# A change to a kernel

A Trainium2 kernel in raw Bass. Each change is traced through the code before it is run; then its result is given, and at the end why.

## The inputs

From the reference program:

~~~python
D_MODEL = 1024
BATCH = 1
SEQ = 256
DEPTH = 1
GRID_W = 64
CTX_LEN = 256
S5_WIDTH = 512
S5_GROUP = 16
S5_GROUPS = S5_WIDTH // S5_GROUP
S5_STATE = 64
SGU_WIDTH = 512
SGU_GROUPS = 8
SGU_GROUP_DIM = SGU_WIDTH // SGU_GROUPS
CHUNK = 128
FFN_HIDDEN = 2816
CONV_K = 3
N_BRANCH = 2
IN_WIDTH = S5_WIDTH + 2 * SGU_WIDTH + N_BRANCH * D_MODEL
N_MOD = 6
EPS = 1e-6
DT_MIN = 1e-3
DT_MAX = 1e-1
kernel_name = 'hybrid_s5_sgu_convffn_block'
~~~

The reference program's inputs, by name, type and shape:

~~~text
x: float32 [1, 256, 1024]
c: float32 [1, 1024]
ctx: float32 [1, 256, 1024]
c_ctx: float32 [1024]
w_ada: float32 [1, 1024, 6144]
b_ada: float32 [1, 6144]
g_mix: float32 [1, 1024]
w_in: float32 [1, 1024, 3584]
s5_a_re: float32 [1, 2, 32, 64]
s5_a_im: float32 [1, 2, 32, 64]
s5_log_step: float32 [1, 2, 32]
s5_b_re: float32 [1, 2, 32, 64, 16]
s5_b_im: float32 [1, 2, 32, 64, 16]
s5_c_re: float32 [1, 2, 32, 16, 64]
s5_c_im: float32 [1, 2, 32, 16, 64]
s5_d: float32 [1, 512]
s5_w_glu: float32 [1, 512, 512]
s5_b_glu: float32 [1, 512]
sgu_ln_g: float32 [1, 512]
sgu_ln_b: float32 [1, 512]
sgu_w: float32 [1, 8, 128, 128]
sgu_b: float32 [1, 8, 128]
w_proj_a: float32 [1, 512, 1024]
w_proj_b: float32 [1, 512, 1024]
b_gate: float32 [1, 2048]
w_out: float32 [1, 1024, 1024]
g_ffn: float32 [1, 1024]
w_up: float32 [1, 1024, 5632]
conv_w: float32 [1, 3, 3, 5632]
conv_b: float32 [1, 5632]
w_down: float32 [1, 2816, 1024]
g_final: float32 [1024]
~~~

## The kernel

This version passes the check below. Parts that the changes do not touch are left out, as marked.

~~~python
from contextlib import ExitStack
import numpy as np
import concourse.bass as bass
from concourse import mybir
F32 = mybir.dt.float32
ALU = mybir.AluOpType
ACT = mybir.ActivationFunctionType
P = 128
D = 1024
KD = D // P
TOK = 256
GRID_W = 64
GRID_H = TOK // GRID_W
S5W = 512
# ... lines 15 to 20 stand in the diff
FFN = 2816
KF = FFN // P
NMOD = 6
EPS = 1e-6
TWO_PI = 2.0 * np.pi
ROUND_MAGIC = 12582912.0
RING = 4
# ... lines 28 to 34 stand in the diff
UNITS = U_OUT + 8
BLK = 8
USLOTS = 11
UP_ROUNDS = KF // USLOTS
# ... lines 39 to 45 stand in the diff
DP = 2 * PAIRS
S5RAW = DP * 2 + DP * H * 4
def build(nc, x_t, ctx_t, pk, s5raw, log_step, early_w, ring_w, up_w, ln, sgu_w, sgu_b, out):
    with ExitStack() as ctx:
        def sb(name, n):
            return ctx.enter_context(nc.sbuf_tensor(name, [P, n], F32))
        def sem(name):
            return ctx.enter_context(nc.semaphore(name))
        bank = [ctx.enter_context(nc.psum_tensor(f"bank{i}", [P, 512], F32)) for i in range(8)]
# ... lines 55 to 58 left out
        ca = ca_region.rearrange("p (r c e h) -> p r c e h", r=2, c=DP, e=T + 1)
# ... lines 60 to 62 left out
        m_toep = m_region.rearrange("p (g m) -> p g m", g=G)
# ... lines 64 to 67 left out
        e_chunk = e_region.rearrange("p (s c) -> p s c", s=2 * CH)
        up_ring = s5_region[:, 0:USLOTS * UNIT].rearrange("p (s n) -> p s n", s=USLOTS)
        x_region = sb("x_region", KD * TOK)
        x_sb = x_region[:, :].rearrange("p (k t) -> p k t", k=KD)
        carry = x_region[:, :].rearrange("p (c s) -> p c s", c=2 * DP)
# ... lines 73 to 79 stand in the diff
        conv = ctx_region[:, 1024:2048].rearrange("p (b n) -> p b n", b=2)
        h_all = sb("h_all", KD * 2 * TOK)[:, :].rearrange("p (k t) -> p k t", k=KD)
        h_x = h_all[:, :, TOK:2 * TOK]
        merged = h_x
# ... lines 84 to 86 left out
        u_x = sb("u_x", 1024)
        y_gelu = u_x[:, :].rearrange("p (m t) -> p m t", m=KS)
        ring_region = sb("ring_region", RING * UNIT)
        ring = ring_region[:, :].rearrange("p (s n) -> p s n", s=RING)
# ... lines 91 to 95 left out
        merge_tmp = sb("merge_tmp", 2 * TOK)[:, :].rearrange("p (b t) -> p b t", b=2)
# ... lines 97 to 99 left out
        squares = z_region[:, 1024:2048].rearrange("p (b n) -> p b n", b=2)
        y_b = z_u
        wide_same, wide_cross = z_region[:, 1024:1536], z_region[:, 1536:2048]
        y_a = z_region[:, 1024:2048].rearrange("p (m t) -> p m t", m=KS)
        entering = merge_tmp.rearrange("p b t -> p (b t)")[:, 0:(BLK - 1) * 2 * DP].rearrange("p (b c) -> p b c", c=2 * DP)
# ... lines 105 to 111 stand in the diff
        scale2 = sb("scale2", KD)
        ones = sb("ones", P)
        ident = sb("ident", P)
        power = sb("power", 2 * (T + 1) * DP)[:, :].rearrange("p (r e c) -> p r e c", r=2, e=T + 1)
        a_raw = sb("a_raw", 3 * DP)
# ... lines 117 to 119 left out
        k_sb = m_region[:, 0:KS * LAGS * H]
        def par(name):
            a, b = _PK[name]
            return pk_sb[:, a:b]
        early = [gate_region[:, k * UNIT:(k + 1) * UNIT] for k in range(2)] + \
# ... lines 125 to 131 stand in the diff
        s_unit = sem("unit_multiplied")
        s_up = [sem(f"up_loaded{i}") for i in range(USLOTS)]
        s_up_used = sem("up_used")
        s_const, s_pad = sem("constants_set"), sem("pad_zeroed")
        s_sq, s_sq_used = sem("squares_ready"), sem("squares_used")
# ... lines 137 to 142 stand in the diff
        s_wsrc, s_tr, s_win = sem("w_src_ready"), sem("transposed"), sem("w_in_evacuated")
        s_ux = sem("u_x_copied")
        s_bpad, s_ca = sem("b_pad_ready"), sem("ca_ready")
        s_u_ps, s_uf, s_u_out, s_uchunk = sem("u_in_psum"), sem("u_feat_ready"), sem("u_stored"), sem("u_chunk_loaded")
        s_z = sem("z_ready")
        s_v_ps, s_v, s_vn = sem("v_in_psum"), sem("v_gelu_ready"), sem("v_normed")
        s_ln = sem("gating_params_loaded")
        s_sgu_ps, s_yb = sem("sgu_in_psum"), sem("y_b_ready")
        s_k_ps, s_k, s_k_out, s_m = sem("k_in_psum"), sem("k_evacuated"), sem("k_stored"), sem("m_loaded")
# ... lines 152 to 158 stand in the diff
        s_xr = sem("x_reloaded")
        s_x1 = sem("x1_ready")
        s_norm2, s_h2 = sem("normed2_ready"), sem("h2_ready")
        s_up_ps, s_upsb, s_conv = sem("up_in_psum"), sem("up_evacuated"), sem("conv_tap")
        s_silu, s_act = sem("silu_ready"), sem("ffn_act_ready")
        s_dn_ps, s_x2, s_fin, s_stored = sem("down_in_psum"), sem("x2_ready"), sem("final_ready"), sem("out_stored")
        s_dve = sem("dve_chain")
        s_pool = sem("pool_chain")
        s_lnvar, s_lnstd = sem("ln_variance_ready"), sem("ln_deviation_ready")
# ... lines 168 to 171 left out
        def ring_ready(pe, u):
            pe.wait_ge(s_ring[u % RING], 16 * (u // RING + 1))
        @block.sync
        def _(sp):
# ... lines 176 to 187 left out
            with sp.Fori(2, full) as i:
                for s in range(RING):
                    sp.wait_ge(s_unit, i * RING + (s - RING + 1))
                    sp.dma_start(ring[:, s, :], ring_w[bass.ds(i * RING + s, 1)].rearrange("a p n -> p (a n)")).then_inc(s_ring[s], 16)
            for u in range(full * RING, UNITS):
                sp.wait_ge(s_unit, u - RING + 1)
                sp.dma_start(ring[:, u % RING, :], ring_w[u]).then_inc(s_ring[u % RING], 16)
            sp.wait_ge(s_y8_ps, 2)
            for s in range(USLOTS):
                sp.dma_start(up_ring[:, s, :], up_w[s]).then_inc(s_up[s], 16)
            with sp.Fori(1, UP_ROUNDS + 1) as r:
                for s in range(USLOTS):
                    sp.wait_ge(s_up_used, r * USLOTS + (s - USLOTS + 1))
                    sp.dma_start(up_ring[:, s, :], up_w[bass.ds(r * USLOTS + s, 1)].rearrange("a p n -> p (a n)")).then_inc(s_up[s], 16)
            for m in range(KD):
                sp.wait_ge(s_fin, m + 1)
                sp.dma_start(out[:, m, :], x_sb[:, m, :]).then_inc(s_stored, 16)
            sp.wait_ge(s_stored, 16 * KD)
# ... lines 206 to 211 stand in the diff
                               pattern=[[-1, P]], channel_multiplier=1).then_inc(s_const, 1)
            pool.memset(b_pad, 0.0).then_inc(s_pad, 1)
            pool.dma_start(sgu_b_sb[0:64, :, :], sgu_b[0:1].partition_broadcast(64)).then_inc(s_ln, 16)
            pool.dma_start(sgu_b_sb[64:128, :, :], sgu_b[1:2].partition_broadcast(64)).then_inc(s_ln, 16)
            pool.wait_ge(s_unit, U_V)
            pool.dma_start(ln_sb, ln.partition_broadcast(P)).then_inc(s_ln, 16)
            pool.dma_start(sgu_w_sb, sgu_w).then_inc(s_ln, 16)
            pool.wait_ge(s_y8_ps, 2)
            pool.dma_start(x_region[:, :], x_t).then_inc(s_xr, 16)
            pool.sem_inc(s_act, 2)
            with pool.Fori(0, KF // 2) as i:
                for b in range(2):
                    pool.wait_ge(s_silu, i * 2 + (b + 1))
                    pool.tensor_tensor(ffn_act[:, bass.ds(i * 2 + b, 1), :].rearrange("p a t -> p (a t)"), silu_sb[:, b, :],
                                       conv[:, b, TOK:2 * TOK], ALU.mult).then_inc(s_act, 1)
        @block.tensor
        def _(pe):
# ... lines 229 to 251 stand in the diff
                    if k == 0 and m % 2 == 0:
                        ring_ready(pe, U_INU + m // 2)
                    mx = pe.matmul(bank[m][:, :], ring[:, U_INU + m // 2, ((m % 2) * KD + k) * P:((m % 2) * KD + k + 1) * P],
# ... lines 255 to 265 stand in the diff
                for r in range(2):
                    pe.wait_ge(s_wsrc, 2 * d + r + 1)
                    for q0 in range(0, PAIRS, 4):
                        if job >= 2:
                            pe.wait_ge(s_win, job - 1)
                        for q in range(4):
                            mx = pe.transpose(bank[4 + job % 2][:, q * P:(q + 1) * P],
                                              w_src[:, d, r, q0 + q].rearrange("p t h -> p (t h)"), ident[:, :])
                        mx.then_inc(s_tr, 1)
                        job += 1
            n_tr = job
            pe.wait_ge(s_mod1, KD)
            for half in range(2):
                u = U_V + half
                ring_ready(pe, u)
                for c in range(2):
                    for kk in range(KD // 2):
                        k = half * (KD // 2) + kk
                        mx = pe.matmul(bank[6 + c][:, :], h_x[:, k, c * P:(c + 1) * P], ring[:, u % RING, kk * 512:(kk + 1) * 512],
# ... lines 285 to 289 left out
            for i in range(2):
                u = U_ZU + i
                ring_ready(pe, u)
                for mm in range(2):
                    for k in range(KD):
                        mx = pe.matmul(bank[4 + i][:, mm * TOK:(mm + 1) * TOK], ring[:, u % RING, (mm * KD + k) * P:(mm * KD + k + 1) * P],
# ... lines 296 to 300 left out
            for q in range(PAIRS):
                m, row = q // 4, 32 * (q % 4)
                base = (m % 2) * LAGS * H
                for d, e0, j0 in ((1, 1, 0), (0, 0, T - 1)):
                    for r in range(2):
                        mx = pe.matmul(bank[6 + m // 2][row:row + 32, base + j0 * H:base + (j0 + T) * H],
# ... lines 307 to 312 left out
            for job in range(8):
# ... lines 314 to 318 left out
                for q in range(q0, q0 + 8):
                    for g2 in range(2):
# ... lines 321 to 323 left out
                        mx = pe.matmul(bank[job % 4][g2 * N:(g2 + 1) * N, (q - q0) * 2 * CH:(q - q0 + 1) * 2 * CH],
                                       w_in_s5[:, d, r, q, g2 * N:(g2 + 1) * N], rhs, start=True, stop=True)
                mx.then_inc(s_e_ps, 1)
# ... lines 327 to 329 left out
            for j in range(4):
                for g2 in range(2):
                    for c in range(2):
                        mx = pe.matmul(bank[6 + j // 2][g2 * 64:(g2 + 1) * 64, (j % 2) * TOK + c * P:(j % 2) * TOK + (c + 1) * P],
                                       v_tok[:, c, (2 * j + g2) * 64:(2 * j + g2 + 1) * 64], sgu_w_sb[:, j, g2 * P:(g2 + 1) * P],
# ... lines 335 to 365 stand in the diff
                gates_and_modulation(i)
# ... lines 367 to 384 stand in the diff
            pe.wait_ge(s_yb, 4)
            for m in range(KS):
                for k in range(KS):
                    mx = pe.matmul(bank[(2, 6)[m // 2]][:, (m % 2) * TOK:(m % 2 + 1) * TOK],
                                   ring[:, U_GLU % RING, (m * KS + k) * P:(m * KS + k + 1) * P], y_gelu[:, k, :],
                                   start=(k == 0), stop=(k == KS - 1))
# ... lines 391 to 406 stand in the diff
                for half, (u, src) in enumerate(((ub, y_b), (ua, y_a))):
                    if m == 0 and half == 1:
                        pe.wait_ge(s_ya, KS)
                    for k in range(KS):
                        mx = pe.matmul(dst[:, (1 - half) * TOK:(2 - half) * TOK], ring[:, u % RING, ((m % 4) * KS + k) * P:((m % 4) * KS + k + 1) * P],
                                       src[:, k, :], start=(k == 0), stop=(k == KS - 1))
# ... lines 413 to 425 stand in the diff
                    pe.wait_ge(s_mg, KD)
                for mm in range(2):
                    for k in range(KD):
# ... lines 429 to 434 stand in the diff
                          stop=(k == KD - 1)).then_inc(s_sq_used, 1)
            pe.wait_ge(s_h2, KD)
            with pe.Fori(0, UP_ROUNDS) as r:
                for s in range(USLOTS):
                    pe.wait_ge(s_up[s], r * 16 + 16)
                    pe.wait_ge(s_upsb, r * USLOTS + max(1, s - 1))
                    for half in range(2):
                        for k in range(KD):
                            mx = pe.matmul(bank[s % 3][:, half * TOK:(half + 1) * TOK], up_ring[:, s, (half * KD + k) * P:(half * KD + k + 1) * P],
                                           h2[:, k, :], start=(k == 0), stop=(k == KD - 1))
                    mx.then_inc(s_up_used, 1)
            pe.wait_ge(s_h2, KD)
            for k in range(KF):
# ... lines 448 to 451 left out
                for m in range(KD):
                    mx = pe.matmul(bank[4 + m // 2][:, (m % 2) * TOK:(m % 2 + 1) * TOK],
                                   up_ring[:, s, (k % 2) * D + m * P:(k % 2) * D + (m + 1) * P], ffn_act[:, k, :],
                                   start=(k == 0 and m % 2 == 0), stop=(k == KF - 1), skip_group_check=True)
                    if k == KF - 1 and m % 2 == 1:
                        mx.then_inc(s_dn_ps, 1)
            for k in range(KD):
                pe.wait_ge(s_sq, 2 * KD + k + 1)
                pe.matmul(bank[3][:, 0:TOK], ones[:, :], squares[:, k % 2, 0:TOK], start=(k == 0),
                          stop=(k == KD - 1)).then_inc(s_sq_used, 1)
        @block.scalar
        def _(act):
            act.sem_inc(s_gate, 1)
            act.sem_inc(s_upsb, 1)
            act.dma_start(pk_sb[:, :], pk).then_inc(s_pk, 16)
            act.dma_start(a_raw[:, 0:2 * DP], s5raw[:, 0:2 * DP]).then_inc(s_raw, 16)
            for g2 in range(2):
# ... lines 469 to 474 stand in the diff
            act.activation(small[:, 2 * DP:3 * DP], small[:, DP:2 * DP], ACT.Exp).then_inc(s_trig, 1)
            act.wait_ge(s_trig_in, 2)
# ... lines 477 to 499 stand in the diff
                act.wait_ge(s_uf, m + 1)
                act.dma_start(u_dram[m].rearrange("p t c -> p (t c)"), u_feat[:, m, :, :].rearrange("p t c -> p (t c)")).then_inc(s_u_out, 16)
            act.wait_ge(s_ada_ps, KD)
            job = 0
            for d in range(2):
                for r in range(2):
                    for q0 in range(0, PAIRS, 4):
                        act.wait_ge(s_tr, job + 1)
                        act.activation(w_in_s5[:, d, r, q0:q0 + 4, :].rearrange("p q m -> p (q m)"), bank[4 + job % 2][:, :],
                                       ACT.Copy).then_inc(s_win, 1)
                        job += 1
                        if job == 4:
                            act.wait_ge(s_u_out, 16 * KS)
                            for tau in range(T):
                                act.dma_start(u_chunk[tau * H:(tau + 1) * H, :, :],
                                              u_dram[:, :, tau, :].rearrange("m (g h) c -> h (m g) c", h=H)).then_inc(s_uchunk, 16)
# ... lines 516 to 521 left out
            for c in range(2):
                act.wait_ge(s_lnvar, c + 1)
                act.activation(bn[:, 18 + c:19 + c], bn[:, 16 + c:17 + c], ACT.Sqrt).then_inc(s_lnstd, 1)
            for b in range(2):
                act.wait_ge(s_k_ps, b + 1)
                act.activation(k_sb[:, 2 * b * LAGS * H:(2 * b + 2) * LAGS * H], bank[6 + b][:, 0:2 * LAGS * H], ACT.Copy).then_inc(s_k, 1)
            act.wait_ge(s_k, 2)
            act.dma_start(k_dram[:].rearrange("m p n -> p m n"), k_sb[:, :].rearrange("p (m n) -> p m n", m=KS)).then_inc(s_k_out, 16)
            for job in range(8):
# ... lines 531 to 533 left out
                act.activation(e_chunk[:, :, col:col + 8].rearrange("p s c -> p c s"), bank[job % 4][:, :].rearrange("p (c s) -> p c s", c=8),
                               ACT.Copy).then_inc(s_e, 1)
            act.wait_ge(s_k_out, 16)
            for tau in range(T):
                act.dma_start(m_toep[tau * H:(tau + 1) * H, :, :],
                              k_dram[:, :, (T - 1 - tau) * H:(2 * T - 1 - tau) * H].rearrange("m (g h) n -> h (m g) n", h=H)).then_inc(s_m, 16)
            act.wait_ge(s_ux, 1)
# ... lines 541 to 546 stand in the diff
                                       ACT.Sigmoid, bias=par("b_gate")[:, bass.ds(m, 1)]).then_inc(s_gate, 1)
            with act.Fori(0, PART1) as i:
# ... lines 549 to 570 stand in the diff
                    act.wait_ge(s_sq_used, KD + k - 1)
                act.activation(squares[:, k % 2, 0:TOK], x_sb[:, k, :], ACT.Square).then_inc(s_sq, 1)
            act.wait_ge(s_sq_used, 2 * KD)
            act.activation(rstd[:, 0:TOK], bank[6][:, 0:TOK], ACT.Sqrt, scale=1.0 / D, bias=EPS).then_inc(s_std, 1)
            act.wait_ge(s_scale2, 1)
            for k in range(KD):
                act.wait_ge(s_norm2, k + 1)
                act.activation(h2[:, k, :], h2[:, k, :], ACT.Identity, scale=scale2[:, k:k + 1],
                               bias=mod2[:, KD + k:KD + k + 1]).then_inc(s_h2, 1)
            for j in range(KF + 1):
                if j < KF:
# ... lines 582 to 584 left out
                    act.activation(up_sb[:, j % 2, :], bank[(j % USLOTS) % 3][:, :], ACT.Copy).then_inc(s_upsb, 1)
# ... lines 586 to 595 left out
            act.wait_ge(s_sq_used, 3 * KD)
            act.activation(rstd[:, 0:TOK], bank[3][:, 0:TOK], ACT.Sqrt, scale=1.0 / D, bias=EPS).then_inc(s_std, 1)
        @block.vector
        def _(dve):
            count = [0]
            def mark(ins):
                count[0] += 1
                ins.then_inc(s_dve, 1)
            def settle():
                dve.wait_ge(s_dve, count[0])
            def tt(o, a, b, op):
                mark(dve.tensor_tensor(o, a, b, op))
            def ts(o, a, s1, s2, op0, op1=None):
                mark(dve.tensor_scalar(o, a, s1, s2, op0, op1) if op1 is not None else dve.tensor_scalar(o, a, s1, None, op0))
            def col(i):
                return small[:, i * DP:(i + 1) * DP]
# ... lines 612 to 617 stand in the diff
            tt(phase, aim, dt, ALU.mult)
            settle()
            ts(turns, phase, 1.0 / TWO_PI, None, ALU.mult)
            settle()
            ts(t0, turns, ROUND_MAGIC, ROUND_MAGIC, ALU.add, ALU.subtract)
            rest, parts = TWO_PI, []
            for _ in range(3):
                e = np.floor(np.log2(rest))
                part = np.floor(rest / 2.0 ** (e - 7)) * 2.0 ** (e - 7)
# ... lines 627 to 695 left out
            def w_source(d, r):
# ... lines 697 to 703 left out
                dve.tensor_tensor(w_src[:, d, r], w_src[:, d, r], s_big, ALU.add if r else ALU.subtract).then_inc(s_wsrc, 1)
                dve.wait_ge(s_wsrc, 2 * d + r + 1)
            dve.wait_ge(s_pad, 1)
            for g2 in range(2):
                rows = slice(g2 * N, (g2 + 1) * N)
                for r in range(2):
                    ins = dve.tensor_copy(b_pad[rows, r, :, g2, :], b_bar[rows, r])
                    if (g2, r) == (1, 1):
                        ins.then_inc(s_bpad, 1)
# ... lines 713 to 715 left out
            dve.wait_ge(s_std, 1)
            mark(dve.reciprocal(rstd[:, :], rstd[:, :]))
            settle()
# ... lines 719 to 726 stand in the diff
                if k % 2 == 1:
                    w_source(k // 4, (k // 2) % 2)
            dve.wait_ge(s_tr, 16)
            E1 = T + 1
# ... lines 731 to 803 left out
            enter = entering.rearrange("p b (r c) -> p b r c", r=2)
# ... lines 805 to 808 left out
            for b in range(1, BLK - 1):
                tt(n_s, q8, enter[:, b - 1], ALU.mult)
                tt(n_c[:, ::-1, :], cross[:, BLK - 1], enter[:, b - 1], ALU.mult)
                dve.wait_ge(s_dve, count[0] - 1)
# ... lines 813 to 817 left out
            first = 2 * CH // BLK // 2
            carry4 = carry.rearrange("p (r c) s -> p r c s", r=2)
            qj = power[:, 0, 0:NJ, :].rearrange("p j c -> p c j").unsqueeze(1).broadcast_to([P, 2, DP, NJ])
            xj = cross[:, 0:NJ].rearrange("p j r c -> p r c j")
            for b in range(CH // BLK):
                h_in = enter[:, first + b - 1].unsqueeze(3).broadcast_to([P, 2, DP, NJ])
# ... lines 824 to 842 stand in the diff
                    dve.wait_ge(s_z, 2)
                t = merge_tmp[:, j % 2, :]
                tt(t.rearrange("p (c q) -> p c q", c=2), bank[6 + j // 2][:, (j % 2) * TOK:(j % 2 + 1) * TOK].rearrange("p (c q) -> p c q", c=2),
                   sgu_b_sb[:, j, :].unsqueeze(1).broadcast_to([P, 2, P]), ALU.add)
# ... lines 847 to 864 stand in the diff
                tt(t[1], src[:, TOK:2 * TOK], gates[:, KD + m, :], ALU.mult)
                settle()
                dve.tensor_tensor(merged[:, m, :], t[0], t[1], ALU.add).then_inc(s_mg, 1)
                dve.wait_ge(s_mg, m + 1)
            dve.wait_ge(s_xr, 16)
# ... lines 870 to 876 stand in the diff
                    dve.scalar_tensor_tensor(out=scale2[:, :], in0=mod2[:, 2 * KD:3 * KD], scalar=1.0, in1=par("g_ffn"), op0=ALU.add,
                                             op1=ALU.mult).then_inc(s_scale2, 1)
                dve.wait_ge(s_unit, U_OUT + 2 * (m // 2) + 2)
                dve.scalar_tensor_tensor(out=x_sb[:, m, :], in0=bank[OUT_BANK[m // 2]][:, (m % 2) * TOK:(m % 2 + 1) * TOK], scalar=mod2[:, m:m + 1],
                                         in1=x_sb[:, m, :], op0=ALU.mult, op1=ALU.add).then_inc(s_x1, 1)
            dve.wait_ge(s_x1, KD)
            dve.wait_ge(s_std, 2)
            mark(dve.reciprocal(rstd[:, 0:TOK], rstd[:, 0:TOK]))
            settle()
            for k in range(KD):
                dve.tensor_tensor(h2[:, k, :], x_sb[:, k, :], rstd[:, 0:TOK], ALU.mult).then_inc(s_norm2, 1)
            taps = [(dy, dx) for dy in (-1, 0, 1) for dx in (-1, 0, 1) if (dy, dx) != (0, 0)]
            cw = par("conv_w").rearrange("p (m k) -> p m k", k=9)
            with dve.Fori(0, KF // 2) as i:
                for b in range(2):
# ... lines 892 to 895 left out
                    dst = [conv[:, b, half * TOK:(half + 1) * TOK] for half in range(2)]
                    tile = [bass.ds(i * 2 + (b + KF * half), 1) for half in range(2)]
                    for half in range(2):
                        dve.tensor_scalar(dst[half], src[half], cw[:, tile[half], 4], par("conv_b")[:, tile[half]],
                                          ALU.mult, ALU.add).then_inc(s_conv, 1)
# ... lines 901 to 930 left out
def kernel(**inputs):
    import concourse.bacc as bacc
    from concourse.bass_utils import run_bass_kernel_spmd
    a = {k: np.asarray(v) for k, v in inputs.items()}
    w_in, w_ada, w_up = a["w_in"][0], a["w_ada"][0], a["w_up"][0]
    ada1 = _tiles(w_ada[:, :2 * D].reshape(D, 2, KD, P).transpose(0, 2, 1, 3).reshape(D, 2 * D), 2)
    ada = _tiles(w_ada[:, 2 * D:], 2)
# ... lines 938 to 953 stand in the diff
    c_re, c_im = (a[n][0].transpose(0, 1, 3, 2) for n in ("s5_c_re", "s5_c_im"))
    s5raw = np.concatenate([per_state(v) for v in (a["s5_a_re"][0], a["s5_a_im"][0], a["s5_b_re"][0], a["s5_b_im"][0], c_re, c_im)], axis=1)
    log_step = a["s5_log_step"][0].reshape(2, PAIRS, 2).transpose(2, 0, 1).reshape(2, DP)
# ... lines 957 to 972 left out
~~~

## The check

Each version is built for the chip and then run in the instruction-level simulator with its race detector on. The run must end, and the outputs must be finite and agree with the reference within bounds. A version can fail by a data race, a semaphore race, a deadlock, NaN or inf, wrong values, a read of memory that it has not written, or a refusal by the build. The simulator fills memory that was never written with NaN and refuses most reads of bytes that still belong to an earlier tile.

## Change 1, to the kernel above

~~~diff
--- before.py
+++ after.py
@@ -15,6 +15,8 @@
 KS = S5W // P
 G, H, N = 32, 16, 64
 PAIRS = G // 2
+CT = 32
+NCT = P // CT
 T = 8
 CH = TOK // T
 LAGS = 2 * T - 1
@@ -28,7 +30,7 @@
 UNIT = 2048
 U_INU, U_ADA1, U_V, U_ZU, U_LOOP = 0, 2, 4, 6, 8
 LOOPS = 4
-PART1 = 3
+PART1, PART2 = 2, 1
 U_GLU = U_LOOP + 4 * LOOPS
 U_PROJ = U_GLU + 1
 U_OUT = U_PROJ + 8
@@ -39,7 +41,7 @@
 _PK = {}
 _at = 0
 for _name, _w in [("c", KD), ("c_ctx", KD), ("b_ada", NMOD * KD), ("g_mix", KD), ("g_ffn", KD), ("g_final", KD),
-                  ("b_gate", 2 * KD), ("b_glu", KS), ("s5_d", KS), ("conv_b", 2 * KF), ("conv_w", 2 * KF * 9)]:
+                  ("b_gate", 2 * KD), ("b_glu", KS), ("s5_d", KS), ("conv_b", 2 * KF), ("pick", 2), ("conv_w", 2 * KF * 9)]:
     _PK[_name] = (_at, _at + _w)
     _at += _w
 PKW = _at
@@ -73,7 +75,7 @@
         ctx_region = sb("ctx_region", KD * TOK)
         ctx_sb = ctx_region[:, :].rearrange("p (k t) -> p k t", k=KD)
         u_chunk = ctx_region[:, :].rearrange("p (g c) -> p g c", g=G)
-        y_chunk = ctx_region[:, 0:1024]
+        y_tok = ctx_region[:, 0:1024]
         y_feat = ctx_region[:, 1024:2048].rearrange("p (m t c) -> p m t c", m=KS, t=T)
         glu_gate = ctx_region[:, 0:1024].rearrange("p (m t) -> p m t", m=KS)
         up_sb = ctx_region[:, 0:1024].rearrange("p (b n) -> p b n", b=2)
@@ -105,7 +107,10 @@
         sgu_b_sb = sb("sgu_b_sb", 512)[:, :].rearrange("p (j q) -> p j q", j=4)
         rstd = sb("rstd", 512)
         pk_sb = sb("pk_sb", PKW)
-        c_silu = sb("c_silu", 2 * KD)[:, :].rearrange("p (k v) -> p k v", k=KD)
+        c_pad = sb("c_pad", KD * CT)[:, :].rearrange("p (k v) -> p k v", k=KD)
+        c_silu = c_pad[:, :, 0:2]
+        rows1 = merge_tmp
+        rows2 = rstd[:, :].rearrange("p (b t) -> p b t", b=2)
         mod1 = sb("mod1", 4 * KD)[:, :].rearrange("p (k a v) -> p k a v", a=2, v=2)
         scale1 = sb("scale1", 2 * KD)[:, :].rearrange("p (k v) -> p k v", v=2)
         mod2 = sb("mod2", 4 * KD)
@@ -125,7 +130,6 @@
                 [s5_region[:, k * UNIT:(k + 1) * UNIT] for k in range(4)] + [ring[:, 2, :], ring[:, 3, :]]
         u_dram = nc.dram_tensor("u_scratch", [KS, P, T, 2 * CH], F32)
         k_dram = nc.dram_tensor("k_scratch", [KS, P, LAGS * H], F32)
-        y_dram = nc.dram_tensor("y_scratch", [KS, P, T, CH], F32)
         s_pk, s_raw, s_x, s_ctx = sem("pk_loaded"), sem("s5_raw_loaded"), sem("x_loaded"), sem("ctx_loaded")
         s_ls = sem("log_step_loaded")
         s_ring = [sem(f"ring_loaded{i}") for i in range(RING)]
@@ -137,6 +141,9 @@
         s_stat, s_std, s_rstd = sem("stat_summed"), sem("std_ready"), sem("rstd_ready")
         s_csilu = sem("c_silu_ready")
         s_early = [sem(f"early_unit_loaded{k}") for k in range(6)]
+        s_cpad = sem("c_pad_zeroed")
+        s_sqx = sem("squares_of_x_ready")
+        s_rows, s_pick = sem("modulation_rows_ready"), sem("modulation_in_psum")
         s_ada_ps, s_mod1, s_scale1 = sem("ada_in_psum"), sem("mod1_ready"), sem("scale1_ready")
         s_norm, s_h = sem("normed_ready"), sem("h_ready")
         s_trig_in, s_trig = sem("trig_args_ready"), sem("act_exp_sin_done")
@@ -152,7 +159,7 @@
         s_e_ps, s_e, s_scan = sem("e_in_psum"), sem("e_evacuated"), sem("scan_step")
         s_gate = sem("gate_ready")
         s_mod2, s_scale2 = sem("mod2_ready"), sem("scale2_ready")
-        s_y8_ps, s_y8, s_y_out, s_yf = sem("y_chunk_in_psum"), sem("y_chunk_ready"), sem("y_stored"), sem("y_feat_loaded")
+        s_y8_ps, s_y8, s_y_tr = sem("y_by_chunk_in_psum"), sem("y_by_chunk_ready"), sem("y_transposed")
         s_y, s_ygelu = sem("y_with_skip_ready"), sem("y_gelu_ready")
         s_glu_ps, s_glu, s_ya = sem("glu_in_psum"), sem("glu_gate_ready"), sem("y_a_ready")
         s_pr_ps, s_mg = sem("proj_in_psum"), sem("merged_ready")
@@ -206,6 +213,7 @@
         @block.gpsimd
         def _(pool):
             pool.memset(ones[:, :], 1.0).then_inc(s_const, 1)
+            pool.memset(c_pad, 0.0).then_inc(s_cpad, 1)
             pool.memset(ident[:, :], 0.0).then_inc(s_pool, 1)
             pool.wait_ge(s_pool, 1)
             pool.affine_select(out=ident[:, :], in_=ident[:, :], compare_op=ALU.not_equal, fill=1.0, base=0,
@@ -229,23 +237,33 @@
             pe.wait_ge(s_const, 1)
             for k in range(KD):
                 pe.wait_ge(s_sq, k + 1)
+                pe.wait_ge(s_sqx, k + 1)
                 pe.matmul(bank[7][:, :], ones[:, :], squares[:, k % 2, :], start=(k == 0),
                           stop=(k == KD - 1)).then_inc(s_sq_used, 1)
             pe.wait_ge(s_csilu, 1)
-            def first_modulation(k):
+            def modulation_rows(dst, unit, count):
+                u3 = unit.rearrange("p (a k n) -> p k a n", a=2, k=KD)
+                for k in range(KD):
+                    c = k % NCT
+                    mx = pe.matmul(dst[c * CT:(c + 1) * CT, :].rearrange("p (a n) -> p a n", a=2), c_pad[:, k, :], u3[:, k],
+                                   start=(k < NCT), stop=(k >= KD - NCT), skip_group_check=True)
+                mx.then_inc(count, 1)
+            def first_rows(k):
                 if k < 6:
                     pe.wait_ge(s_early[k], 16)
                 else:
                     ring_ready(pe, U_ADA1 + k - 6)
-                if k == 1:
+                if k == 3:
                     pe.wait_ge(s_std, 1)
-                if k >= 2:
-                    pe.wait_ge(s_mod1, k - 1)
+                elif k >= 4:
+                    pe.wait_ge(s_mod1, k - 3)
+                modulation_rows(bank[4 + k % 4][:, 0:2 * P], early[k], s_ada_ps)
+            def first_pick(k):
+                pe.wait_ge(s_rows, k + 1)
                 for a in range(2):
-                    for kk in range(KD):
-                        mx = pe.matmul(bank[6 + k % 2][:, 2 * a:2 * a + 2], early[k][:, (a * KD + kk) * P:(a * KD + kk + 1) * P],
-                                       c_silu[:, kk, :], start=(kk == 0), stop=(kk == KD - 1))
-                mx.then_inc(s_ada_ps, 1)
+                    mx = pe.matmul(bank[4 + k % 4][:, 2 * P + 2 * a:2 * P + 2 * a + 2], rows1[:, k % 2, a * P:(a + 1) * P], par("pick"),
+                                   start=True, stop=True)
+                mx.then_inc(s_pick, 1)
             def u_of_tile(k):
                 pe.wait_ge(s_h, 2 * (k + 1))
                 for m in range(KS):
@@ -255,11 +273,15 @@
                                    h_all[:, k, :], start=(k == 0), stop=(k == KD - 1))
                     if k == KD - 1:
                         mx.then_inc(s_unit, 1)
-            first_modulation(0)
-            for k in range(1, KD):
-                first_modulation(k)
-                u_of_tile(k - 1)
-            u_of_tile(KD - 1)
+            first_rows(0)
+            first_rows(1)
+            first_pick(0)
+            for k in range(KD):
+                if k + 2 < KD:
+                    first_rows(k + 2)
+                if k + 1 < KD:
+                    first_pick(k + 1)
+                u_of_tile(k)
             pe.wait_ge(s_const, 2)
             job = 0
             for d in range(2):
@@ -335,31 +357,34 @@
                                        start=True, stop=True)
                 if j % 2 == 1:
                     mx.then_inc(s_sgu_ps, 1)
+            mod_rows = bank[3][:, 2 * P:4 * P]
             def gates_and_modulation(i):
                 for b in range(2):
-                    for a in range(2):
-                        slot = (U_LOOP + 2 * b + a) % RING
-                        pe.wait_ge(s_ring[slot], (i + (U_LOOP // RING + 1)) * 16)
-                        if a == 0:
-                            pe.wait_ge(s_gate, i * 4 + (2 * b + 1))
-                            for mm in range(2):
-                                for k in range(KD):
-                                    mx = pe.matmul(bank[4 + b][:, mm * TOK:(mm + 1) * TOK], ring[:, slot, (mm * KD + k) * P:(mm * KD + k + 1) * P],
-                                                   h_x[:, k, :], start=(k == 0), stop=(k == KD - 1))
-                        else:
-                            for mm in range(2):
-                                for k in range(KD):
-                                    mx = pe.matmul(bank[3][:, bass.ds(i * 4 + (2 * b + mm), 1)],
-                                                   ring[:, slot, (mm * KD + k) * P:(mm * KD + k + 1) * P],
-                                                   c_silu[:, k, 0:1], start=(k == 0), stop=(k == KD - 1))
-                        mx.then_inc(s_unit, 1)
-            def modulation_unit(u, m0):
+                    slot = (U_LOOP + 2 * b) % RING
+                    pe.wait_ge(s_ring[slot], (i + (U_LOOP // RING + 1)) * 16)
+                    modulation_rows(mod_rows, ring[:, slot, :], s_unit)
+                    slot = (U_LOOP + 2 * b + 1) % RING
+                    pe.wait_ge(s_ring[slot], (i + (U_LOOP // RING + 1)) * 16)
+                    pe.wait_ge(s_gate, i * 4 + (2 * b + 1))
+                    for mm in range(2):
+                        for k in range(KD):
+                            mx = pe.matmul(bank[4 + b][:, mm * TOK:(mm + 1) * TOK], ring[:, slot, (mm * KD + k) * P:(mm * KD + k + 1) * P],
+                                           h_x[:, k, :], start=(k == 0), stop=(k == KD - 1))
+                    mx.then_inc(s_unit, 1)
+                    pe.wait_ge(s_rows, i * 2 + (KD + b + 1))
+                    for mm in range(2):
+                        mx = pe.matmul(bank[3][:, bass.ds(i * 4 + (2 * b + mm), 1)], rows2[:, b, mm * P:(mm + 1) * P], par("pick")[:, 0:1],
+                                       start=True, stop=True)
+                    mx.then_inc(s_pick, 1)
+            def later_rows(u):
                 ring_ready(pe, u)
+                modulation_rows(mod_rows, ring[:, u % RING, :], s_unit)
+            def later_pick(n):
+                pe.wait_ge(s_rows, KD + n + 1)
                 for mm in range(2):
-                    for k in range(KD):
-                        mx = pe.matmul(bank[3][:, m0 + mm:m0 + mm + 1], ring[:, u % RING, (mm * KD + k) * P:(mm * KD + k + 1) * P],
-                                       c_silu[:, k, 0:1], start=(k == 0), stop=(k == KD - 1))
-                mx.then_inc(s_unit, 1)
+                    mx = pe.matmul(bank[3][:, 2 * n + mm:2 * n + mm + 1], rows2[:, n % 2, mm * P:(mm + 1) * P], par("pick")[:, 0:1],
+                                   start=True, stop=True)
+                mx.then_inc(s_pick, 1)
             pe.wait_ge(s_z, 2)
             pe.wait_ge(s_e, 8)
             with pe.Fori(0, PART1) as i:
@@ -367,18 +392,29 @@
             pe.wait_ge(s_m, 16 * T)
             pe.wait_ge(s_scan, 1)
             for g2 in range(2):
-                for q in range(PAIRS):
-                    dst = bank[g2][:, q * CH:(q + 1) * CH]
-                    pe.matmul(dst, m_toep[:, 2 * q + g2, :], u_chunk[:, 2 * q + g2, CH:2 * CH], start=True, stop=False)
-                    for d, e0 in ((0, 1), (1, 0)):
-                        for r in range(2):
-                            rhs = carry[g2 * N:(g2 + 1) * N, (r * 2 + d) * PAIRS + q, :]
-                            if d == 1:
-                                rhs = rhs[:, ::-1]
-                            mx = pe.matmul(dst, ca[g2 * N:(g2 + 1) * N, r, d * PAIRS + q, e0:e0 + T, :].rearrange("p e h -> p (e h)"),
-                                           rhs, start=False, stop=(d == 1 and r == 1))
+                half = slice(g2 * N, (g2 + 1) * N)
+                for part in (None, (0, 0, 1), (0, 1, 1), (1, 0, 0), (1, 1, 0)):
+                    for j in range(P // H // 2):
+                        for m in range(KS):
+                            q = m * (P // H // 2) + j
+                            dst = bank[g2][m * CH:(m + 1) * CH, j * P:(j + 1) * P]
+                            if part is None:
+                                pe.matmul(dst, u_chunk[:, 2 * q + g2, CH:2 * CH], m_toep[:, 2 * q + g2, :], start=True, stop=False,
+                                          skip_group_check=True)
+                                continue
+                            d, r, e0 = part
+                            mx = pe.matmul(dst, carry[half, (r * 2 + d) * PAIRS + q, :],
+                                           ca[half, r, d * PAIRS + q, e0:e0 + T, :].rearrange("p e h -> p (e h)"),
+                                           start=False, stop=(d == 1 and r == 1), skip_group_check=True)
                 mx.then_inc(s_y8_ps, 1)
-            with pe.Fori(PART1, LOOPS) as i:
+            with pe.Fori(PART1, PART1 + PART2) as i:
+                gates_and_modulation(i)
+            pe.wait_ge(s_y8, 2)
+            for tau in range(T):
+                mx = pe.transpose(bank[tau // 4][:, (tau % 4) * P:(tau % 4 + 1) * P], y_tok[:, tau * P:(tau + 1) * P], ident[:, :])
+                if tau % 4 == 3:
+                    mx.then_inc(s_y_tr, 1)
+            with pe.Fori(PART1 + PART2, LOOPS) as i:
                 gates_and_modulation(i)
             ring_ready(pe, U_GLU)
             pe.wait_ge(s_ygelu, 1)
@@ -391,16 +427,19 @@
                 if m == 1:
                     mx.then_inc(s_glu_ps, 1)
             mx.then_inc(s_unit, 1)
+            pe.wait_ge(s_mod2, 1)
             for m in range(KD):
-                ub = U_PROJ + 4 * (m // 4)
-                ua = ub + 1
+                um = U_PROJ + 4 * (m // 4)
+                ub, ua = um + 2, um + 3
+                if m % 2 == 0:
+                    later_rows(um + (m % 4) // 2)
                 dst = bank[PROJ_BANK[m % 4]]
                 if m >= 4:
                     pe.wait_ge(s_mg, m - 3)
                 elif m == 0:
                     pe.wait_ge(s_gate, 4 * LOOPS + 1)
                 elif m == 3:
-                    pe.wait_ge(s_y8, 2)
+                    pe.wait_ge(s_y, 2 * KS)
                 if m % 4 == 0:
                     ring_ready(pe, ub)
                     ring_ready(pe, ua)
@@ -413,13 +452,10 @@
                     if m % 4 == 3 and half == 0:
                         mx.then_inc(s_unit, 1)
                 mx.then_inc(s_unit if m % 4 == 3 else s_pr_ps, 1)
-                if m % 4 == 3:
-                    if m == 3:
-                        pe.wait_ge(s_mod2, 1)
-                    for i in range(2):
-                        modulation_unit(ub + 2 + i, 2 * KD + 4 * (m // 4) + 2 * i)
+                if m % 2 == 1:
+                    later_pick(2 * LOOPS + m // 2)
             for i in range(4):
-                modulation_unit(U_OUT + 2 * i, 3 * KD + 2 * i)
+                later_rows(U_OUT + 2 * i)
                 u = U_OUT + 2 * i + 1
                 ring_ready(pe, u)
                 if i == 0:
@@ -429,6 +465,7 @@
                         mx = pe.matmul(bank[OUT_BANK[i]][:, mm * TOK:(mm + 1) * TOK], ring[:, u % RING, (mm * KD + k) * P:(mm * KD + k + 1) * P],
                                        merged[:, k, :], start=(k == 0), stop=(k == KD - 1))
                 mx.then_inc(s_unit, 1)
+                later_pick(2 * LOOPS + 4 + i)
             for k in range(KD):
                 pe.wait_ge(s_sq, KD + k + 1)
                 pe.matmul(bank[6][:, 0:TOK], ones[:, :], squares[:, k % 2, 0:TOK], start=(k == 0),
@@ -469,6 +506,13 @@
                 act.dma_start(a_raw[g2 * N:(g2 + 1) * N, 2 * DP:3 * DP], log_step[g2:g2 + 1].partition_broadcast(N)).then_inc(s_ls, 16)
             act.dma_start(m_region[:, 2304:2304 + 1024], s5raw[:, 2 * DP:2 * DP + 1024]).then_inc(s_raw, 16)
             act.dma_start(e_region[:, 0:1024], s5raw[:, 2 * DP + 1024:2 * DP + 2048]).then_inc(s_raw, 16)
+            act.wait_ge(s_ctx, 16)
+            for k in range(KD):
+                if k >= 2:
+                    act.wait_ge(s_sq_used, k - 1)
+                act.activation(squares[:, k % 2, 0:TOK], ctx_sb[:, k, :], ACT.Square).then_inc(s_sq, 1)
+            act.wait_ge(s_sq_used, KD)
+            act.activation(rstd[:, :], bank[7][:, :], ACT.Sqrt, scale=1.0 / D, bias=EPS).then_inc(s_std, 1)
             act.wait_ge(s_ls, 32)
             act.activation(small[:, 0:DP], a_raw[:, 2 * DP:3 * DP], ACT.Exp).then_inc(s_trig, 1)
             act.wait_ge(s_trig_in, 1)
@@ -477,23 +521,22 @@
             act.activation(small[:, 5 * DP:6 * DP], small[:, 4 * DP:5 * DP], ACT.Sin).then_inc(s_trig, 1)
             act.activation(small[:, 6 * DP:7 * DP], small[:, 4 * DP:5 * DP], ACT.Sin, scale=0.5).then_inc(s_trig, 1)
             act.wait_ge(s_pk, 16)
+            act.wait_ge(s_cpad, 1)
             act.activation(c_silu.rearrange("p k v -> p v k"), pk_sb[:, 0:2 * KD].rearrange("p (v k) -> p v k", v=2),
                            ACT.Silu).then_inc(s_csilu, 1)
-            act.wait_ge(s_ctx, 16)
-            act.wait_ge(s_x, 16)
-            for k in range(KD):
-                if k >= 2:
-                    act.wait_ge(s_sq_used, k - 1)
-                act.activation(squares[:, k % 2, 0:TOK], ctx_sb[:, k, :], ACT.Square)
-                act.activation(squares[:, k % 2, TOK:2 * TOK], x_sb[:, k, :], ACT.Square).then_inc(s_sq, 1)
-            act.wait_ge(s_sq_used, KD)
-            act.activation(rstd[:, :], bank[7][:, :], ACT.Sqrt, scale=1.0 / D, bias=EPS).then_inc(s_std, 1)
+            def first_rows(k):
+                act.wait_ge(s_ada_ps, k + 1)
+                act.activation(rows1[:, k % 2, :], bank[4 + k % 4][:, 0:2 * P], ACT.Copy).then_inc(s_rows, 1)
+            first_rows(0)
+            first_rows(1)
             for k in range(KD):
                 act.wait_ge(s_scale1, k + 1)
                 for v in (1, 0):
                     act.wait_ge(s_norm, 2 * k + 2 - v)
                     part = h_all[:, k, (1 - v) * TOK:(2 - v) * TOK]
                     act.activation(part, part, ACT.Identity, scale=scale1[:, k, v:v + 1], bias=mod1[:, k, 0, v:v + 1]).then_inc(s_h, 1)
+                if k + 2 < KD:
+                    first_rows(k + 2)
             for m in range(KS):
                 act.wait_ge(s_unit, m + 1)
                 act.activation(u_feat[:, m, :, :], bank[m][:, :].rearrange("p (c t) -> p t c", t=T), ACT.Copy).then_inc(s_uf, 1)
@@ -541,6 +584,8 @@
             def gate_sigmoids(i):
                 for b in range(2):
                     act.wait_ge(s_unit, i * 4 + (U_LOOP + 2 * b + 1))
+                    act.activation(rows2[:, b, :], bank[3][:, 2 * P:4 * P], ACT.Copy).then_inc(s_rows, 1)
+                    act.wait_ge(s_unit, i * 4 + (U_LOOP + 2 * b + 2))
                     for mm in range(2):
                         m = i * 4 + (2 * b + mm)
                         act.activation(gates[:, bass.ds(m, 1), :].rearrange("p a t -> p (a t)"), bank[4 + b][:, mm * TOK:(mm + 1) * TOK],
@@ -549,22 +594,23 @@
                 gate_sigmoids(i)
             act.wait_ge(s_y8_ps, 2)
             for b in range(2):
-                act.activation(y_chunk.rearrange("p (q g c) -> p g q c", g=2, c=CH)[:, b], bank[b][:, :].rearrange("p (q c) -> p q c", c=CH),
-                               ACT.Copy).then_inc(s_y8, 1)
-            act.wait_ge(s_y8, 2)
-            for tau in range(T):
-                act.dma_start(y_dram[:, :, tau, :].rearrange("m (g h) c -> h (m g) c", h=H),
-                              y_chunk[tau * H:(tau + 1) * H, :].rearrange("p (g c) -> p g c", g=G)).then_inc(s_y_out, 16)
-            act.wait_ge(s_y_out, 16 * T)
-            act.dma_start(y_feat.rearrange("p m t c -> p m (t c)"), y_dram[:].rearrange("m p t c -> p m (t c)")).then_inc(s_yf, 16)
-            with act.Fori(PART1, LOOPS) as i:
+                act.activation(y_tok.rearrange("p (t g b h) -> p b g t h", t=T, b=2, h=H)[:, b],
+                               bank[b][:, :].rearrange("p (g t h) -> p g t h", g=4, t=T), ACT.Copy).then_inc(s_y8, 1)
+            with act.Fori(PART1, PART1 + PART2) as i:
                 gate_sigmoids(i)
-            act.wait_ge(s_y, KS)
+            act.wait_ge(s_y, 2 * KS)
             act.activation(y_gelu.rearrange("p m (c t) -> p m t c", t=T), y_feat, ACT.Gelu_apprx_tanh).then_inc(s_ygelu, 1)
+            with act.Fori(PART1 + PART2, LOOPS) as i:
+                gate_sigmoids(i)
             for m in range(KS):
                 act.wait_ge(*((s_unit, U_GLU + 1) if m // 2 else (s_glu_ps, 1)))
                 act.activation(glu_gate[:, m, :], bank[(2, 6)[m // 2]][:, (m % 2) * TOK:(m % 2 + 1) * TOK], ACT.Sigmoid,
                                bias=par("b_glu")[:, m:m + 1]).then_inc(s_glu, 1)
+            for n in range(2 * LOOPS, 2 * LOOPS + 8):
+                m = n - 2 * LOOPS
+                u = U_PROJ + 4 * (m // 2) + m % 2 if m < 4 else U_OUT + 2 * (m - 4)
+                act.wait_ge(s_unit, u + 1)
+                act.activation(rows2[:, n % 2, :], bank[3][:, 2 * P:4 * P], ACT.Copy).then_inc(s_rows, 1)
             for k in range(KD):
                 act.wait_ge(s_x1, k + 1)
                 if k >= 2:
@@ -612,6 +658,11 @@
             are, aim = a_raw[:, 0:DP], a_raw[:, DP:2 * DP]
             dt, re_dt, mag, phase, red, sin, sinh = (col(i) for i in range(7))
             t0, t1, t2, t3, k_re, k_im, den, turns = (col(i) for i in range(7, 15))
+            dve.wait_ge(s_x, 16)
+            for k in range(KD):
+                if k >= 2:
+                    dve.wait_ge(s_sq_used, k - 1)
+                dve.tensor_tensor(squares[:, k % 2, TOK:2 * TOK], x_sb[:, k, :], x_sb[:, k, :], ALU.mult).then_inc(s_sqx, 1)
             dve.wait_ge(s_raw, 48)
             dve.wait_ge(s_trig, 1)
             dve.tensor_tensor(re_dt, are, dt, ALU.mult).then_inc(s_trig_in, 1)
@@ -719,8 +770,8 @@
             for k in range(KD):
                 for src, off in ((ctx_sb, 0), (x_sb, TOK)):
                     dve.tensor_tensor(h_all[:, k, off:off + TOK], src[:, k, :], rstd[:, off:off + TOK], ALU.mult).then_inc(s_norm, 1)
-                dve.wait_ge(s_ada_ps, k + 1)
-                dve.tensor_tensor(mod1[:, k], bank[6 + k % 2][:, 0:4].rearrange("p (a v) -> p a v", v=2),
+                dve.wait_ge(s_pick, k + 1)
+                dve.tensor_tensor(mod1[:, k], bank[4 + k % 4][:, 2 * P:2 * P + 4].rearrange("p (a v) -> p a v", v=2),
                                   par("b_ada")[:, k:k + KD + 1:KD].unsqueeze(2).broadcast_to([P, 2, 2]), ALU.add).then_inc(s_mod1, 1)
                 dve.wait_ge(s_mod1, k + 1)
                 dve.tensor_scalar(scale1[:, k, :], mod1[:, k, 1, :], 1.0, par("g_mix")[:, k:k + 1], ALU.add, ALU.mult).then_inc(s_scale1, 1)
@@ -824,19 +875,23 @@
                 t_sj = wide_same[:, 0:NJ * 2 * DP].rearrange("p (r c j) -> p r c j", r=2, j=NJ)
                 t_cj = wide_cross[:, 0:NJ * 2 * DP].rearrange("p (r c j) -> p r c j", r=2, j=NJ)
                 local = e_chunk[:, (first + b) * BLK:(first + b) * BLK + NJ, :].rearrange("p j (r c) -> p r c j", r=2)
-                dst = carry4[:, :, :, b * BLK + 1:(b + 1) * BLK]
-                mark(dve.tensor_copy(carry4[:, :, :, b * BLK], enter[:, first + b - 1]))
+                by_dir = [(slice(0, PAIRS), carry4[:, :, 0:PAIRS, :]), (slice(PAIRS, DP), carry4[:, :, PAIRS:DP, ::-1])]
+                for cols, c4 in by_dir:
+                    mark(dve.tensor_copy(c4[:, :, :, b * BLK], enter[:, first + b - 1][:, :, cols]))
                 settle()
                 tt(t_sj, qj, h_in, ALU.mult)
                 tt(t_cj[:, ::-1], xj, h_in, ALU.mult)
                 settle()
-                tt(dst, local, t_sj, ALU.add)
-                settle()
-                ins = dve.tensor_tensor(dst, dst, t_cj, ALU.add)
-                if b == CH // BLK - 1:
-                    ins.then_inc(s_scan, 1)
-                else:
-                    mark(ins)
+                for cols, c4 in by_dir:
+                    tt(c4[:, :, :, b * BLK + 1:(b + 1) * BLK], local[:, :, cols], t_sj[:, :, cols], ALU.add)
+                settle()
+                for cols, c4 in by_dir:
+                    dst = c4[:, :, :, b * BLK + 1:(b + 1) * BLK]
+                    ins = dve.tensor_tensor(dst, dst, t_cj[:, :, cols], ALU.add)
+                    if b == CH // BLK - 1 and cols.stop == DP:
+                        ins.then_inc(s_scan, 1)
+                    else:
+                        mark(ins)
             for j in range(4):
                 dve.wait_ge(s_sgu_ps, j // 2 + 1)
                 if j == 0:
@@ -847,18 +902,20 @@
                 settle()
                 dve.tensor_tensor(y_b[:, j, :], z_u[:, j, :], t, ALU.mult).then_inc(s_yb, 1)
             dve.wait_ge(s_yb, 4)
-            dve.wait_ge(s_yf, 16)
-            for m in range(KS):
-                dve.scalar_tensor_tensor(out=y_feat[:, m], in0=u_x[:, m * TOK:(m + 1) * TOK].rearrange("p (t c) -> p t c", t=T), scalar=par("s5_d")[:, m:m + 1], in1=y_feat[:, m],
-                                         op0=ALU.mult, op1=ALU.add).then_inc(s_y, 1)
-            dve.wait_ge(s_unit, U_GLU)
+            for b in range(2):
+                dve.wait_ge(s_y_tr, b + 1)
+                y_ps = bank[b][:, :].rearrange("p (t m c) -> p m t c", t=4, m=KS)
+                for m in range(KS):
+                    dve.scalar_tensor_tensor(out=y_feat[:, m, 4 * b:4 * b + 4], in0=u_x[:, m * TOK:(m + 1) * TOK].rearrange("p (t c) -> p t c", t=T)[:, 4 * b:4 * b + 4],
+                                             scalar=par("s5_d")[:, m:m + 1], in1=y_ps[:, m], op0=ALU.mult, op1=ALU.add).then_inc(s_y, 1)
+            dve.wait_ge(s_pick, KD + 2 * LOOPS)
             dve.tensor_tensor(mod2[:, 0:2 * KD], bank[3][:, 0:2 * KD], par("b_ada")[:, 2 * KD:4 * KD], ALU.add).then_inc(s_mod2, 1)
             for m in range(KS):
                 dve.wait_ge(s_glu, m + 1)
                 dve.tensor_tensor(y_a[:, m, :], y_gelu[:, m, :], glu_gate[:, m, :], ALU.mult).then_inc(s_ya, 1)
             dve.wait_ge(s_gate, 4 * LOOPS + 1)
             for m in range(KD):
-                dve.wait_ge(*((s_unit, U_PROJ + 4 * (m // 4) + 2) if m % 4 == 3 else (s_pr_ps, m - m // 4 + 1)))
+                dve.wait_ge(*((s_unit, U_PROJ + 4 * (m // 4) + 4) if m % 4 == 3 else (s_pr_ps, m - m // 4 + 1)))
                 src = bank[PROJ_BANK[m % 4]]
                 t = merge_tmp[:, 0, :], merge_tmp[:, 1, :]
                 tt(t[0], src[:, 0:TOK], gates[:, m, :], ALU.mult)
@@ -870,7 +927,7 @@
             dve.wait_ge(s_mod2, 1)
             for m in range(KD):
                 if m == KD - 2:
-                    dve.wait_ge(s_unit, U_OUT + 7)
+                    dve.wait_ge(s_pick, KD + 2 * LOOPS + 8)
                     dve.tensor_tensor(mod2[:, 2 * KD:4 * KD], bank[3][:, 2 * KD:4 * KD], par("b_ada")[:, 4 * KD:6 * KD],
                                       ALU.add).then_inc(s_mod2, 1)
                     dve.wait_ge(s_mod2, 2)
@@ -938,16 +995,17 @@
     w_u, w_zu, w_v, w_gate = w_in[:, :512], w_in[:, 512:1024], w_in[:, 1024:1536], w_in[:, 1536:]
     gate = _tiles(w_gate, 2)
     v_units = w_v.reshape(2, 4, P, 512).transpose(0, 2, 1, 3).reshape(2, P, UNIT)
-    loop = np.stack([gate, ada[:8]], axis=1).reshape(4 * LOOPS, P, UNIT)
+    loop = np.stack([ada[:8], gate], axis=1).reshape(4 * LOOPS, P, UNIT)
     pa, pb = _tiles(a["w_proj_a"][0], 4), _tiles(a["w_proj_b"][0], 4)
     last = np.stack([ada[12:16], _tiles(a["w_out"][0], 2)], axis=1).reshape(8, P, UNIT)
     ring_w = np.concatenate([_tiles(w_u, 2), ada1[6:8], v_units, _tiles(w_zu, 2), loop, _tiles(a["s5_w_glu"][0], 4),
-                             pb[0:1], pa[0:1], ada[8:10], pb[1:2], pa[1:2], ada[10:12], last], axis=0)
+                             ada[8:10], pb[0:1], pa[0:1], ada[10:12], pb[1:2], pa[1:2], last], axis=0)
     up = w_up.reshape(KD, P, 2, KF, P).transpose(3, 1, 2, 0, 4).reshape(KF, P, UNIT)
     down = a["w_down"][0].reshape(KF // 2, 2, P, D).transpose(0, 2, 1, 3).reshape(KF // 2, P, UNIT)
     conv_w = a["conv_w"][0].reshape(9, 2 * KF, P).transpose(2, 1, 0).reshape(P, -1)
+    pick = np.tile(np.eye(CT, 2, dtype=np.float32), (NCT, 1))
     pk = np.concatenate(_features(a["c"][0], a["c_ctx"], a["b_ada"][0], a["g_mix"][0], a["g_ffn"][0], a["g_final"], a["b_gate"][0],
-                                  a["s5_b_glu"][0], a["s5_d"][0], a["conv_b"][0]) + [conv_w], axis=1)
+                                  a["s5_b_glu"][0], a["s5_d"][0], a["conv_b"][0]) + [pick, conv_w], axis=1)
     def per_state(v):
         v = v.reshape(2, PAIRS, 2, N, -1)
         return v.transpose(2, 3, 0, 1, 4).reshape(P, -1)
~~~

### Trace

1. Hunks in order.
- Constants: `CT = 32`, `NCT = 4`, `PART1, PART2 = 2, 1`; the pack gains `pick`.
- Buffers: `y_tok` takes ctx_region 0:1024, `c_pad` replaces `c_silu`'s own storage, `rows1` aliases `merge_tmp`, `rows2` aliases `rstd`, and `y_dram` goes.
- Semaphores: `s_cpad`, `s_sqx`, `s_rows`, `s_pick`, `s_y_tr`; `s_y_out` and `s_yf` go.
- Pool: memset of `c_pad`.
- PE: modulation as rows in four column tiles (banks 4..7, later bank 3), a pick matmul, the reordered gate loop, y with swapped operands in banks 0 and 1, PE transposes of y, and a new order of projection and modulation units.
- Scalar: earlier squares, row copies, y evacuation without DRAM.
- Vector: squares of x, carry stored reversed for d=1, y read from PSUM, new wait counts.
- Host: unit order and the pick matrix.

2. Squares. Scalar writes columns 0:256 and Vector 256:512 of `squares[:, k % 2]`; each waits `s_sq_used >= k-1` from k=2. PE waits both `s_sq` and `s_sqx` at k+1. For k=2 the reuse needs 1, given by PE's k=0 matmul. The `s_raw` DMAs are issued by Scalar before its squares, so Vector's later `s_raw` 48 does not close a cycle.

3. Is `modulation_rows` numerically sound? Tile c = k%4 writes partitions 32c..32c+31, 256 columns. k=0..3 start, one per quadrant; k=4..7 accumulate into quadrants 0..3. The Trainium skill's PSUM page puts the clear of a starting matmul at bank × written quadrants, so the four starts do not disturb each other. Then `pick`, an eye(32,2) repeated four times, sums the quadrants. All 128 partitions are written before Scalar copies them. `c_pad` is zeroed under `s_cpad` before Silu fills two columns. This holds.

4. First modulation handshake. PE issues rows 0, rows 1, pick 0, then for k=0: rows 2, pick 1, u(0). Pick 0 needs `s_rows` 1 from Scalar. u(0) needs `s_h` 2, hence `s_scale1` 1, hence `s_pick` 1. At k=1, rows 3 into bank 7 needs `s_std`, and pick 2 needs `s_rows` 3, which Scalar gives at the end of its k=0. Rows 4 into bank 4 needs `s_mod1` 1, so Vector's read of that bank is over. Last: rows 7 at k=5 need `s_mod1` 4. `rows1[:, 0]` is rewritten for tile 2 only after `s_scale1` 1, so after pick 0. No cycle and no reuse fault.

5. Gate loop. At i=0, b=0 the rows unit brings `s_unit` from 8 to 9; Scalar waits 8+0+1=9, copies, and raises `s_rows` to 9. PE waits `s_gate` 1 (preset), the gate unit makes 10, Scalar waits 10, and pick waits `s_rows` 9. At b=1: `s_unit` 11 and 12, `s_gate` 3, `s_rows` 10. At i=3, b=1: `s_unit` 23 and 24, `s_rows` 16. PE rewrites bank 3's upper half only after the copy that `s_rows` reports. Counts agree, and the host stack `[ada[:8], gate]` matches the slot order.

6. y matmuls, the rewritten core. The loop is `for part in (None, ...)`, inside it j over 4, inside it m over 4, with `dst = bank[g2][m * CH:(m + 1) * CH, j * P:(j + 1) * P]`. For part None every call has `start=True, stop=False`. Shapes: stationary [128,32], moving [128,128], output 32 partitions by 128 columns; legal.
Question: do the sixteen groups in one bank keep their written bits until the later parts add?
- g2=0, None, j=0, m=0: partitions 0..31, columns 0..127, start. It clears the bits of bank 0 in quadrant 0, then sets columns 0..127.
- j=1, m=0: the same quadrant, columns 128..255, start. The skill's PSUM page says a starting matmul clears the bits over the whole 2 KiB bank of that quadrant, not only its own columns. Columns 0..127 lose their bits; their data stay.
- j=2 and j=3 repeat this. After the part, quadrant 0 has bits only on columns 384..511. Quadrants 1..3 go the same way.
- Part (0,0,1), j=0, m=0, `start=False`: the bit is clear, so the product overwrites the Toeplitz product and sets the bit. The same happens at j=1 and j=2. At j=3 it adds.
- Parts (0,1,1), (1,0,0), (1,1,0) then add normally everywhere.
So in both banks three of four column blocks hold only the carry terms, without `u_chunk` times `m_toep`. The old loop finished each group before the next start, so a clear there could not hurt. `skip_group_check=True` only turns off the grouping check; it restores no bits. The down projection shows the contrasting form, `start=(k == 0 and m % 2 == 0)`.

7. Does the loss reach the output? Scalar copies all of banks 0 and 1 to `y_tok`; the layout (t g b h) gives feature 32j+16g2+h within block m, which is right for the surviving data. The transposes place [feature, (m c)] in banks 0 and 1, and Vector adds the skip term into `y_feat`, then gelu, GLU, projection. The within-chunk response is missing for 24 of 32 groups, with finite values throughout.

8. Do the y waits hold, so that nothing stops earlier? Transposes wait `s_y8` 2; Vector waits `s_y_tr` b+1 per bank; Scalar waits `s_y` 8 after gate loop 2 and before loop 3, while PE raises `s_y_tr` before loop 3. No cycle. The carry tail: `s_scan` rides on the second of two in-order Vector writes, as with `s_bpad`.

9. Projection. U_PROJ=25: m=0 rows unit 25, m=2 rows unit 26, m=3 ends units 27 and 28, so `s_unit` is 29, and Vector waits 25+4. Unit 28's load needs 25, met after GLU. Picks end at 8+8+8=24, which Vector awaits; columns 2n run 16..31. `s_mod2` 1 guards bank 3 before unit 25. `rstd` is rewritten by Sqrt only after PE matmuls issued behind the last pick. Lines defining PROJ_BANK and OUT_BANK are not printed.

10. Forecast: the synchronisation traced closes, the run should end, and the outputs should be finite but wrong. The fault is certain on every schedule, since PE order alone produces it: repeated starts in one bank and quadrant clear the bits of open groups.

Verdict before the run: it gives wrong values (chance of passing: 4 in 100).

### Result

The version passed the check.

## Why change 1 passed

A near version failed with a data race:

~~~text
PsumBankConflict: PSUM bank conflict (core 0): PE WRITE(bank0) and the earlier PE WRITE(bank0) both use PSUM bank 0, partitions 0-31, and nothing orders them: the earlier instruction is PE instruction #561 and engine PE is only synchronized with PE instructions through #526. PSUM collision: two Tensor Engine matmuls from different row tiles (stationary operands at SBUF partitions 0 and 64, tiling mode 64x32) write the same PSUM bank quadrant (partitions 0-31 and 0-31) without ordering. The PE array runs different row tiles of one tiling mode concurrently; on trn2 this is NRT error 1004 (PSUM_COLLISION) at 4 or more fp32 columns per matmul and silently wrong sums at 1-2 columns.
[cut]
~~~

From that version to this one (the hunks that bear on the fault; one other is left out):

~~~diff
--- before.py
+++ after.py
@@ -392,20 +392,20 @@
             pe.wait_ge(s_m, 16 * T)
             pe.wait_ge(s_scan, 1)
-            for g8 in range(P // H):
-                g2 = g8 % 2
+            for g2 in range(2):
                 half = slice(g2 * N, (g2 + 1) * N)
                 for part in (None, (0, 0, 1), (0, 1, 1), (1, 0, 0), (1, 1, 0)):
-                    for m in range(KS):
-                        g = m * (P // H) + g8
-                        dst = bank[g8 // 4][m * CH:(m + 1) * CH, (g8 % 4) * P:(g8 % 4 + 1) * P]
-                        if part is None:
-                            pe.matmul(dst, u_chunk[:, g, CH:2 * CH], m_toep[:, g, :], start=True, stop=False, skip_group_check=True)
-                            continue
-                        d, r, e0 = part
-                        lhs = carry[half, (r * 2 + d) * PAIRS + g // 2, :]
-                        mx = pe.matmul(dst, lhs, ca[half, r, d * PAIRS + g // 2, e0:e0 + T, :].rearrange("p e h -> p (e h)"),
-                                       start=False, stop=(d == 1 and r == 1), skip_group_check=True)
-                if g8 % 4 == 3:
-                    mx.then_inc(s_y8_ps, 1)
+                    for j in range(P // H // 2):
+                        for m in range(KS):
+                            q = m * (P // H // 2) + j
+                            dst = bank[g2][m * CH:(m + 1) * CH, j * P:(j + 1) * P]
+                            if part is None:
+                                pe.matmul(dst, u_chunk[:, 2 * q + g2, CH:2 * CH], m_toep[:, 2 * q + g2, :], start=True, stop=False,
+                                          skip_group_check=True)
+                                continue
+                            d, r, e0 = part
+                            mx = pe.matmul(dst, carry[half, (r * 2 + d) * PAIRS + q, :],
+                                           ca[half, r, d * PAIRS + q, e0:e0 + T, :].rearrange("p e h -> p (e h)"),
+                                           start=False, stop=(d == 1 and r == 1), skip_group_check=True)
+                mx.then_inc(s_y8_ps, 1)
             with pe.Fori(PART1, PART1 + PART2) as i:
                 gates_and_modulation(i)
~~~

The easiest place to break is the row tile of the y matmuls. The carry operands are `carry[half, ...]` and `ca[half, ...]`, at start partition 0 or 64, while m selects the 32-partition output quadrant.

The line that keeps this right is `dst = bank[g2][m * CH:(m + 1) * CH, j * P:(j + 1) * P]`, with `half` taken from the same g2. Bank 0 therefore gets 64-row products only from partitions 0-63, and bank 1 only from 64-127. The kernel before the change also used `bank[g2]`.

The near version used `bank[g8 // 4]` with `g2 = g8 % 2`, so four consecutive g8 of alternating halves shared a bank. Its message names row tiles 0 and 64, mode 64x32, both writing bank 0, partitions 0-31, unordered. The colliding pair is likely carry products of an even and an odd g8. The message supplies the deciding rule; the PSUM page agrees that different row tiles may not share a bank at the same time.

The repeated `start=True` over j is not explained by the run. By the PSUM page, later starts clear the bits of earlier columns. The pass shows only that the output stayed within bounds: either the simulator clears less, or the loss is small. Neither was run separately, and the chip remains open.

The trace in hindsight. Step 10 went wrong: it called the result of step 6 "certain on every schedule". From `start=True, stop=False` over four j, step 6 applied the PSUM page's whole-bank clear, and step 10 concluded that the checker must see wrong values. That reading of the page is correct for trn2, and the pass does not refute it for the chip. Two things were assumed: that the simulator clears the same region, and that losing the Toeplitz term in 24 of 32 groups exceeds bounds that are not printed. Step 7 showed that the term reaches the output, but never its size.

No step visited row tiles. Step 6 recorded only the [128,32] stationary shape of part None; the carry products have 64 rows, as `half = slice(g2 * N, (g2 + 1) * N)` shows. Setting that beside `bank[g2]` would have found and closed the real risk.

Step 8 was right about `s_scan`: it rides on the later of two in-order Vector writes, the form that `s_bpad` has in the kernel that passes, and the race detector reported nothing here. The counts, such as 29 units and 24 picks, hold.

To carry over. When K=64 matmuls from both partition halves are re-laid into PSUM, check that no bank quadrant receives both row tiles of one tiling mode without a wait or an explicit drain between them. Treat repeated starts in a shared bank quadrant as a separate chip question that a simulator pass does not settle.
